# A change to a kernel

A Trainium2 kernel in Tile. Each change is traced through the code before it is run; then its result is given, and at the end why.

## The inputs

From the reference program:

~~~python
D_MODEL = 2048
BATCH = 1
SEQ = 256
DEPTH = 1
DEC_BATCH = 8
DEC_SEQ = 8
PAST_LEN = 2048
PAGE_SIZE = 128
D_SSM = D_MODEL // 2
SSM_GROUP = 16
N_SSM_GROUPS = D_SSM // SSM_GROUP
SSM_STATE = 64
D_CONV = D_MODEL // 2
CONV_WIDTH = 31
D_IN_PROJ = D_SSM + 2 * D_CONV + 2 * D_MODEL
N_EXPERT_GROUPS = 4
EXPERTS_PER_GROUP = 8
N_EXPERTS = N_EXPERT_GROUPS * EXPERTS_PER_GROUP
TOP_K_IN_GROUP = 2
D_EXPERT = D_MODEL // 8
ALPHA = (2 * DEPTH) ** 0.25
BETA = (8 * DEPTH) ** -0.25
LN_EPS = 1e-5
ADA_CHUNKS = 6
kernel_name = "gated_s5_conformer_hmoe_decoder_step"
_first_inputs = setup_inputs
_narrow_inputs = setup_inputs
~~~

The reference program's inputs, by name, type and shape:

~~~text
x_prompt: float32 [1, 256, 2048]
x_sample: float32 [8, 8, 2048]
c_prompt: float32 [1, 2048]
c_sample: float32 [8, 2048]
state_ssm_re: float32 [1, 8, 64, 64]
state_ssm_im: float32 [1, 8, 64, 64]
state_conv: float32 [1, 8, 30, 1024]
w_ada: float32 [1, 2048, 12288]
b_ada: float32 [1, 12288]
w_in: float32 [1, 2048, 7168]
ssm_a_re: float32 [1, 64, 64]
ssm_a_im: float32 [1, 64, 64]
ssm_log_dt: float32 [1, 64]
ssm_b_re: float32 [1, 64, 64, 16]
ssm_b_im: float32 [1, 64, 64, 16]
ssm_c_re: float32 [1, 64, 16, 64]
ssm_c_im: float32 [1, 64, 16, 64]
ssm_d: float32 [1, 1024]
w_s5_val: float32 [1, 1024, 2048]
w_s5_gate: float32 [1, 1024, 2048]
conv_w: float32 [1, 31, 1024]
conv_b: float32 [1, 1024]
conv_ln_g: float32 [1, 1024]
conv_ln_b: float32 [1, 1024]
w_conv_pw: float32 [1, 1024, 2048]
w_out: float32 [1, 2048, 2048]
ln1_g: float32 [1, 2048]
ln1_b: float32 [1, 2048]
moe_w_group: float32 [1, 2048, 4]
moe_b_group: float32 [1, 4]
moe_w_router: float32 [1, 2048, 32]
moe_b_router: float32 [1, 32]
moe_w_up: float32 [1, 32, 2048, 256]
moe_w_gate: float32 [1, 32, 2048, 256]
moe_w_down: float32 [1, 32, 256, 2048]
ln2_g: float32 [1, 2048]
ln2_b: float32 [1, 2048]
~~~

## The kernel

This version passes the check below. Parts that the changes do not touch are left out, as marked.

~~~python
import contextlib
import itertools
import math
import numpy as np
import concourse.bass as bass
import concourse.tile as tile
from concourse import mybir
F32 = mybir.dt.float32
F32R = mybir.dt.float32r
BF = mybir.dt.bfloat16
I32 = mybir.dt.int32
AF = mybir.ActivationFunctionType
OP = mybir.AluOpType
AX = mybir.AxisListType.X
PSUM = bass.MemoryType.PSUM
DRAM = bass.MemoryType.DRAM
D = 2048
KT = D // 128
SEQ = 256
NB = 8
TS = 8
T = SEQ + NB * TS
NS = 1 + NB
# ... lines 24 to 36 left out
TOK = ((0, 128), (128, 128), (256, 64))
# ... lines 38 to 60 left out
GROUPS, TILES, RARE = [], [], []
GBASE = [0] * NE
for _r in ORDER:
    GBASE[_r] = len(GROUPS)
    for _i, _k in enumerate(TILES_OF[_r]):
        if _i >= len(ALWAYS[_r]):
            RARE.append(len(TILES))
        TILES.append((_r, _k, len(GROUPS), 32 * (len(GROUPS) - GBASE[_r])))
# ... lines 69 to 72 left out
for _i, (_r, _k, _, _) in enumerate(TILES):
    if _i in RARE or _k == 4 or _r in FINS:
        continue
    if not PACKS or PACKS[-1][1] + 32 * _k > 128:
        PACKS.append([[], 0])
    assert PACKS[-1][1] % (32 * _k) == 0
    PACKS[-1][0].append((_i, PACKS[-1][1]))
    PACKS[-1][1] += 32 * _k
for _i, (_p, _) in enumerate(PACKS):
    for _t, _s in _p:
        PACK[_t] = _i, _s, _t == _p[-1][0]
C_ID, C_TAU, C_N = 0, 128, 192
R_TRI, R_IO, R_EI, R_31E, R_RG, R_G32, R_SEL = 0, 128, 256, 257, 289, 389, 489
R_SEQ = R_SEL + 8
R_CAP = R_SEQ + 3 * NS
R_N = R_CAP + NE
E_S1, E_S2, E_SEL, E_EI, E_GB, E_TK, E_RW, E_COL = 0, 32, 96, 160, 161, 162, 166, 168
E_N = E_COL + 4 * NT
def constants():
# ... lines 92 to 100 left out
    r[:, R_RG:R_RG + NG] = [k for k, _ in GROUPS]
    r[:, R_G32:R_G32 + NG] = [32 * g for _, g in GROUPS]
# ... lines 103 to 105 left out
    for i in range(2):
        r[:, R_SEQ + NS * i] = 1
    r[p[:64], R_SEQ + 2 * NS + 1 + p[:64] // TS] = 1
# ... lines 109 to 119 left out
    for t, (_, ng, g0, _) in enumerate(TILES):
        e[:, E_COL + t:E_N:NT] = g0 + np.arange(4) % ng
    return c, r, e
def bc(ap, shape):
    return ap.to_broadcast(shape)
def build(tc, A, O):
    nc = tc.nc
    V, S, GP, PE, SY = nc.vector, nc.scalar, nc.gpsimd, nc.tensor, nc.sync
    opened = []
    def pool(**k):
        cm = tc.tile_pool(**k)
        p = cm.__enter__()
        opened.append(cm)
# ... lines 133 to 136 left out
    _, dr = pool(name="dr", bufs=1, space=DRAM)
    _, pp = pool(name="pp", bufs=1, space=PSUM)
    _, p0 = pool(name="p0", bufs=1)
    cmr1, pr1 = pool(name="pr1", bufs=1, side="right")
    cmr2, pr2 = pool(name="pr2", bufs=1, side="right")
    cma, pa = pool(name="pa", bufs=1)
    def acc():
        return pp.tile([128, 512], F32, name="acc", tag="acc", bufs=4)
    def s5p(name="s5p"):
        return pp.tile([128, 512], F32, name=name, tag="s5p", bufs=2)
    def tpp(name="tpp"):
        return pp.tile([128, 512], F32, name=name, tag="tpp", bufs=1)
    def stg(name="stg", shape=(128, T), dt=F32):
        return pa.tile(list(shape), dt, name=name, tag="stg", bufs=7)
    def mm(out, l, r, a, b, skip=True):
        return PE.matmul(out, lhsT=l, rhs=r, start=a, stop=b, skip_group_check=skip)
    tt, ts, stt = V.tensor_tensor, V.tensor_scalar, V.scalar_tensor_tensor
    gt = GP.tensor_tensor
    kc = p0.tile([128, C_N], F32, name="kc")
    S.dma_start(out=kc, in_=A["kc"])
    ident = kc[:, C_ID:C_ID + 128]
    tau = kc[:, C_TAU:C_TAU + 64]
    ones = p0.tile([128, 128], F32, name="ones")
    GP.memset(ones, 1.0)
    ada = p0.tile([128, 96, NS], F32, name="ada", tag="ada")
# ... lines 162 to 167 stand in the diff
    xT_d = dr.tile([KT, 128, T], F32, name="xT_d")
    up_d = dr.tile([8, 128, PW], F32, name="up_d")
    gt_d = dr.tile([32, 128, T], F32, name="gt_d")
    B_d = dr.tile([2, 8, 128, 256], F32R, name="B_d")
    u_d = dr.tile([2, 8, 128, T], F32R, name="u_d")
    us_d = dr.tile([8, 128, T], F32, name="us_d")
    e_d = dr.tile([94, DS], F32, name="e_d")
    w_ada = A["w_ada"][0].rearrange("(k p) m -> p k m", p=128)
    w_in = A["w_in"][0].rearrange("(k p) m -> p k m", p=128)
    w_val = A["w_s5_val"][0].rearrange("(k p) m -> p k m", p=128)
    w_gat = A["w_s5_gate"][0].rearrange("(k p) m -> p k m", p=128)
    w_pw = A["w_conv_pw"][0].rearrange("(k p) m -> p k m", p=128)
# ... lines 180 to 197 stand in the diff
    PE.transpose(ps[:, 0:128], cN[:, 0:128], ident)
    PE.transpose(ps[:, 128:144], cN[:KT, 128:256], ident[:KT, :KT])
    V.tensor_copy(scT[:, :, 1:NS].rearrange("p k b -> p b k"), ps[:, 0:128].rearrange("p (b k) -> p b k", b=NB))
    V.tensor_copy(scT[:, :, 0], ps[:, 128:144])
    def bias_rows():
        bn = stg("bn")
        S.dma_start(out=bn[:96, :128], in_=A["b_ada"][0].rearrange("(k p) -> k p", p=128))
        ps = tpp()
        PE.transpose(ps[:, :96], bn[:96, :128], ident[:96, :96])
# ... lines 207 to 248 stand in the diff
        root = S.activation(tmp, v, AF.Sqrt)
        V.reciprocal(y, tmp)
        tt(tmp, y, y, op=OP.mult)
        tt(tmp, tmp, v, op=OP.mult)
        ts(tmp, tmp, -0.5, 1.5, op0=OP.mult, op1=OP.add)
        tt(y, y, tmp, op=OP.mult)
        return root
    xnT = [pr2.tile([128, 8, T], F32, name=f"xnT{h}", tag=("Y0", "Y1")[h]) for h in range(2)]
    sdb = p0.tile([128, T], F32, name="sdb", tag="sdb")
    def ln0():
        st = stg("st")
        mv = stg("mv")
        for i, (t0, n) in enumerate(TOK):
            for c in range(4):
                V.bn_stats(st[:n, 24 * i + 6 * c:24 * i + 6 * c + 6], xt[i][:n, 512 * c:512 * c + 512])
            V.bn_aggr(mv[:n, 2 * i:2 * i + 2], st[:n, 24 * i:24 * i + 24].rearrange("p (c s) -> p c s", s=6))
            rstd_(mv[:n, 2 * i + 1:2 * i + 2], mv[:n, 16 + i:17 + i], mv[:n, 8 + i:9 + i])
            ts(xt[i][:n], xt[i][:n], mv[:n, 2 * i:2 * i + 1], mv[:n, 8 + i:9 + i], op0=OP.subtract, op1=OP.mult)
# ... lines 267 to 269 left out
        for k in range(KT):
            ps = s5p()
            for i, (t0, n) in enumerate(TOK):
                PE.transpose(ps[:, t0:t0 + n], xt[i][:n, 128 * k:128 * k + 128], ident[:n, :n])
            S.copy(xnT[k // 8][:, k % 8, :], ps[:, :T])
            yield
        ps = tpp()
        for i, (t0, n) in enumerate(TOK):
            mm(ps[:, t0:t0 + n], bc(mv[:n, 24 + i:25 + i], [n, 128]), ident[:n, :n], True, True)
        V.tensor_copy(sdb, ps[:, :T])
        yield
    h_hi = pa.tile([128, KT, T], F32R, name="h_hi", tag="H0")
    h_lo = pa.tile([128, KT, T], F32R, name="h_lo", tag="H1")
    def modulate(out, src, gain, shift):
        ts(out[:, :SEQ], src[:, :SEQ], gain[:, 0:1], shift[:, 0:1], op0=OP.mult, op1=OP.add)
        o, s = (a[:, SEQ:T].rearrange("p (b t) -> p b t", b=NB) for a in (out, src))
        tt(o, s, bc(gain[:, 1:NS, None], [128, NB, TS]), op=OP.mult)
        tt(o, o, bc(shift[:, 1:NS, None], [128, NB, TS]), op=OP.add)
    def make_h(k):
        h = stg("h")[:, :T]
        modulate(h, xnT[k // 8][:, k % 8, :], ada[:, 16 + k, :], ada[:, k, :])
        S.copy(h_hi[:, k, :], h)
# ... lines 292 to 305 left out
        tt(out, out, c.bitcast(F32), op=OP.mult)
    def s5_setup():
        misc = pa.tile([128, 1280], F32, name="misc", tag="us")
        pr, vn, h0s = misc[:, 0:130], misc[:, 256:384], misc[:, 512:1024]
        GP.dma_start(out=pr[0:32, :128], in_=A["ssm_a_re"][0].rearrange("(q h) p -> q (h p)", h=2))
        GP.dma_start(out=pr[32:64, :128], in_=A["ssm_a_im"][0].rearrange("(q h) p -> q (h p)", h=2))
        GP.dma_start(out=pr[64:96, 128:130], in_=A["ssm_log_dt"][0].rearrange("(q h) -> q h", h=2))
        V.tensor_copy(pr[64:96, :128].rearrange("q (h p) -> q h p", h=2), bc(pr[64:96, 128:130, None], [32, 2, 64]))
        ps = tpp()
        PE.transpose(ps[:, :96], pr[:96, :128], ident[:96, :96])
        are, aim, ldt = sp[:, 0, :], sp[:, 1, :], sp[:, 2, :]
        V.tensor_copy(sp[:, 0:3, :], ps[:, :96].rearrange("p (a q) -> p a q", a=3))
        w = pa.tile([128, 16, 32], F32, name="w5", tag="mk")
# ... lines 319 to 322 left out
        tt(w[4], dt_, are, op=OP.mult)
        exp_(mag, w[4], w[2], w[3], wi)
        tt(phi, dt_, aim, op=OP.mult)
# ... lines 326 to 328 left out
        tt(w[5], phi, ph.bitcast(F32), op=OP.subtract)
        cos = pr1.tile([128, NQ, 64], F32, name="cos", tag="ta")
        sin = pr1.tile([128, NQ, 64], F32, name="sin", tag="tb")
        a = pr2.tile([128, NQ, 64], F32, name="ta_", tag="Wa")
        b = pr2.tile([128, NQ, 64], F32, name="tb_", tag="Wb")
        n = pr2.tile([128, NQ, 64], F32, name="tn_", tag="S")
        tb = bc(tau[:, None, :], [128, NQ, 64])
        tt(a, bc(ph.bitcast(F32)[:, :, None], [128, NQ, 64]), tb, op=OP.mult)
        yield 2400
        tt(b, bc(w[5][:, :, None], [128, NQ, 64]), tb, op=OP.mult)
        yield 2200
        tt(n, a, b, op=OP.add)
# ... lines 341 to 350 left out
        tt(a, a, b, op=OP.add)
# ... lines 352 to 366 left out
        tt(den, are, are, op=OP.mult)
        tt(t1, aim, aim, op=OP.mult)
        tt(den, den, t1, op=OP.add)
        V.reciprocal(den, den)
        tt(kre, abr, are, op=OP.mult)
        tt(t1, abi, aim, op=OP.mult)
        tt(kre, kre, t1, op=OP.add)
        tt(kre, kre, den, op=OP.mult)
        tt(kim, abi, are, op=OP.mult)
        tt(t1, abr, aim, op=OP.mult)
        tt(kim, kim, t1, op=OP.subtract)
        tt(kim, kim, den, op=OP.mult)
# ... lines 379 to 385 left out
        tt(bb, bN, kr, op=OP.mult)
        tt(t2, bN, ki, op=OP.mult)
# ... lines 388 to 410 left out
        cN = pr2.tile([128, 2, 8, 2, 64], F32, name="cN", tag="Wa")
        for r, nm in enumerate(("ssm_c_re", "ssm_c_im")):
            GP.dma_start(out=cN[:, r, :, 0, :], in_=A[nm][0].rearrange("(f g) k p -> (g k) f p", f=8))
        yield 0
        V.tensor_copy(cN[:, :, :, 1, :], cN[:, :, :, 0, :])
# ... lines 416 to 418 left out
        for r in range(2):
            for f4 in range(2):
                ps = tpp()
                for i in range(4):
                    PE.transpose(ps[:, 128 * i:128 * i + 128], cN[:, r, 4 * f4 + i].rearrange("p d k -> p (d k)"), ident)
                pv = ps.rearrange("p (j h k) -> p j h k", j=16, h=2)
                for h in range(2):
                    hs = slice(64 * h, 64 * h + 64)
# ... lines 427 to 429 left out
        for i, nm in enumerate(("ssm_d", "conv_b", "conv_ln_g", "conv_ln_b")):
            GP.dma_start(out=vn[8 * i:8 * i + 8, :128], in_=A[nm][0].rearrange("(k p) -> k p", p=128))
        for i, nm in enumerate(("ln1_g", "ln1_b")):
            GP.dma_start(out=vn[32 + 16 * i:48 + 16 * i, :128], in_=A[nm][0].rearrange("(k p) -> k p", p=128))
        ps = tpp()
        PE.transpose(ps[:, :64], vn[:64, :128], ident[:64, :64])
        V.tensor_copy(vT, ps[:, :64])
        cwn = pr2.tile([32, DS], F32, name="cwn", tag="Wb")
        GP.dma_start(out=cwn[:CW], in_=A["conv_w"][0])
        ps = tpp()
        pick = ident[:CW, 0:32].rearrange("p (r s) -> p s r", s=4)
# ... lines 441 to 448 left out
        V.tensor_reduce(oneh, ident.rearrange("p (a c) -> p c a", a=4), axis=AX, op=OP.add)
        yield 700
        h0 = p0.tile([128, 2, NB, NQ], F32, name="h0", tag="h0")
        cst["h0"] = h0
        for r, nm in enumerate(("state_ssm_re", "state_ssm_im")):
            v = A[nm][0].rearrange("b (q h) p -> (b q) (h p)", h=2)
# ... lines 455 to 457 left out
        ps = tpp()
        for i in range(4):
            PE.transpose(ps[:, 128 * i:128 * i + 128], h0s[:, 128 * i:128 * i + 128], ident)
        V.tensor_copy(h0.rearrange("p r b q -> p (r b q)"), ps)
        yield 500
    def split(raw_ap, n):
        hi = pa.tile([128, 1024], F32R, name="whi", tag="whi", bufs=2)
        lo = pa.tile([128, 1024], F32R, name="wlo", tag="wlo", bufs=2)
        with tc.high_priority(offset=100):
            S.copy(hi[:, :n], raw_ap)
# ... lines 468 to 473 left out
    def gemm(wv, c0, nk, xh, xl, evac):
        pss = []
        def load(k0):
            raw = raw_tile()
            SY.dma_start(out=raw.rearrange("p (k m) -> p k m", k=4), in_=wv[:, k0:k0 + 4, c0:c0 + 256])
            return split(raw, 1024)
        def prod(k0, hi, lo):
            if not pss:
                pss.extend(acc() for _ in range(2))
            for k4 in range(4):
                k = k0 + k4
# ... lines 485 to 490 left out
        for k0 in range(0, nk, 4):
            yield load, prod, k0
    class Side:
        def __init__(self, *g):
            self.g, self.debt = list(g), 0.0
        def give(self, ns):
            self.debt += ns
            while self.g and self.debt > 0:
                c = next(self.g[0], None)
                if c is None:
                    self.g.pop(0)
                else:
                    self.debt -= c
            if not self.g:
                self.debt = 0.0
        def flush(self):
            self.give(1e12)
    hh = (lambda k: h_hi[:, k, :]), (lambda k: h_lo[:, k, :])
    first = [acc() for _ in range(4)] + [s5p() for _ in range(2)]
    def k_outer(k):
        make_h(k)
        raw = raw_tile()
        SY.dma_start(out=raw[:, :768], in_=w_in[:, k, 0:768])
        hi, lo = split(raw[:, :768], 768)
        for m in range(6):
# ... lines 516 to 527 stand in the diff
                setup.give(800)
            else:
# ... lines 530 to 535 stand in the diff
    def ev_us(j, ps):
        uf = stg("uf")[:, :T]
        uh, ul = stg("uh", (128, T), F32R), stg("ul", (128, T), F32R)
        S.copy(uf, ps)
        S.dma_start(out=us_d[j], in_=uf)
        S.copy(uh, ps)
        tt(ul, ps, uh.bitcast(F32), op=OP.subtract)
        for x, part in enumerate((uh, ul)):
            sp_ = GP.dma_start(out=u_d[x, j], in_=part)
        if j == 7:
            with tc.issue_after(sp_.ins):
                for h in range(2):
                    GP.dma_start(out=xT_d[8 * h:8 * h + 8].rearrange("k p t -> p k t"), in_=xnT[h])
                GP.dma_start(out=O["conv_s"][0, :, 0:CW - 1 - TS], in_=A["state_conv"][0, :, TS:CW - 1])
    for m in range(6):
        ev_us(m, first[m][:, :T])
    uca, pds, later = {}, {}, []
    sc = A["state_conv"][0].rearrange("(i b) t c -> (b t) i c", i=2)
    def ev_ua(j, ps):
        c = j - 8
        uca[c] = stg("uca")
        S.copy(uca[c][:, :T], ps)
        pd = pds[c] = pr2.tile([128, PW], F32, name="pd", tag="pd", bufs=2)
        GP.dma_start(out=pd[:4 * (CW - 1), 32:288].rearrange("p (i c) -> p i c", i=2), in_=sc[:, :, 128 * c:128 * c + 128])
    def ev_ub(j, ps):
        c = j - 16
        s = stg("ucb")
# ... lines 563 to 565 left out
        def tail():
            ps_ = pd[:, PS:PS + NB * PB].rearrange("p (b t) -> p b t", b=NB)
            tp = tpp()
            for i in range(2):
                PE.transpose(tp[:, 120 * i:120 * i + 120], pd[:120, 32 + 128 * i:160 + 128 * i], ident[:120, :120])
            S.copy(ps_[:, :, 0:CW - 1], tp[:, :240].rearrange("p (b t) -> p b t", b=NB))
            S.copy(ps_[:, :, CW - 1:], a[:, SEQ:T].rearrange("p (b t) -> p b t", b=NB))
            S.copy(pd[:, CW - 1:PS], a[:, :SEQ])
# ... lines 574 to 576 left out
            tp = tpp()
            PE.transpose(tp[:94, :128], a[:, 226:320], ident)
            e = stg("uce")
            V.tensor_copy(e[:94, :128], tp[:94, :128])
            GP.dma_start(out=e_d[:, 128 * c:128 * c + 128], in_=e[:94, :128])
        later.append(tail)
    def ev_g(j, ps):
        s = stg("gt")
        S.activation(s[:, :T], ps, AF.Sigmoid)
        S.dma_start(out=gt_d[j - 24], in_=s[:, :T])
    y_hl = {}
    spare = {}
    def s5():
        cos, sin, Cl, h0 = (cst[k] for k in ("cos", "sin", "Cl", "h0"))
        mag, cm, sm = sp[:, 3, :], sp[:, 4, :], sp[:, 5, :]
        fp = p0.tile([128, 2, NQ], F32, name="fp")
        def load(ft):
            Bs = pr2.tile([128, 4, 2, 128], F32R, name="Bs", tag="Bq", bufs=1)
            us = pa.tile([128, 4, T], F32R, name="us", tag="us")
            for q in range(4):
                rows = slice(32 * q, 32 * q + 32)
# ... lines 598 to 603 left out
        spare["T"] = pr2.tile([128, 1920], F32, name="s5T", tag="T")
        spare["S"] = pr2.tile([128, 2048], F32, name="s5S", tag="S")
        tA, tB = (spare[k][:, :1280].rearrange("p (s q t) -> p s q t", s=5, q=4) for k in "TS")
        y_hl["hi"] = pr2.tile([128, 8, T], F32R, name="y_hi", tag="Y0")
        y_hl["lo"] = pr2.tile([128, 8, T], F32R, name="y_lo", tag="Y1")
        for b in range(4):
            q0 = 8 * b
            W = (pr2.tile([128, 5, 8, 64], F32, name="Wre", tag="Wa"),
                 pr2.tile([128, 5, 8, 64], F32, name="Wim", tag="Wb"))
            mk = pa.tile([128, 8, 64], F32, name="mk", tag="mk")
            V.tensor_copy(mk, bc(mag[:, q0:q0 + 8, None], [128, 8, 64]))
            V.memset(mk[:, :, 0:1], 0.0)
            yield 1600
            def tab(x, w, qs):
                if w == 0:
                    return bc(x[:, None, qs, :], [128, 4, 4, 64])
                return bc(x[:, qs, None, 0:TS], [128, 4, NB, TS])
# ... lines 621 to 624 left out
            for f in range(2):
                ft = 2 * b + f
                Bs, us = stack
                for j in range(4):
                    for r in range(2):
                        ps = s5p()
                        mm(ps[:, :T], Bs[:, j, r, :], us[:, j, :], True, True)
                        S.copy(W[r][:, :, 4 * f + j, :], ps[:, :T].rearrange("p (s t) -> p s t", s=5))
                if ft < 7:
                    stack = load(ft + 1)
                qs = slice(q0 + 4 * f, q0 + 4 * f + 4)
# ... lines 636 to 668 left out
            for r in range(2):
                ws = W[r][:, 4].rearrange("p q (s t) -> p q s t", s=NB)
                tv = t3[:, r, :64].rearrange("p (q s) -> p q s", q=8)
# ... lines 672 to 677 left out
            for f in range(2):
# ... lines 679 to 704 left out
                S.copy(y_hl["hi"][:, ft, :], yg[:, :T])
                tt(y_hl["lo"][:, ft, :], yg[:, :T], y_hl["hi"][:, ft, :].bitcast(F32), op=OP.subtract)
                yield 900
        for r, (np_, ns_) in enumerate((("re_p", "re_s"), ("im_p", "im_s"))):
            tp = tpp()
            e = stg("fe")
            PE.transpose(tp[:32, :128], fp[:, r, :], ident)
            V.tensor_copy(e[:32, :128], tp[:32, :128])
            GP.dma_start(out=O[np_][0, 0].rearrange("(q h) p -> q (h p)", h=2), in_=e[:32, :128])
            for i in range(2):
                tp = tpp()
                PE.transpose(tp[:, :128], h0[:, r, 4 * i:4 * i + 4, :].rearrange("p b q -> p (b q)"), ident)
                e = stg("fe")
                V.tensor_copy(e[:, :128], tp[:, :128])
# ... lines 719 to 722 left out
    wide = pa.tile([128, 4, 8, 32], F32, name="wide", tag="ct")
    vf = pa.tile([128, 8, T], F32, name="vf", tag="U")
    def conv():
        for c in range(8):
            gt(wide, bc(cwS[:, c, :, :, None], [128, 4, 8, 32]), bc(oneh[:, None, None, :], [128, 4, 8, 32]), op=OP.mult)
            for t0, n, o0, m in ((0, CW - 3 + SEQ, 0, SEQ), (PS, NB * PB - 2, SEQ, NB * TS)):
                xs = [spare[k][:, 1280 + 304 * i:1584 + 304 * i] for k in "TS" for i in range(2)]
                for j, x in enumerate(xs):
                    v = up_d[c, 32 * j:32 * j + 32, t0:t0 + n]
                    GP.dma_start(out=x[:, :n], in_=bass.AP(v.tensor, v.offset, [[1, 4]] + list(v.ap)))
                yield 3500
                ps, lead = s5p("cv"), None
                for r in range(8):
                    rows = slice(0, 128 if r < 7 else 96)
                    for j in (3, 0, 1, 2):
# ... lines 738 to 742 left out
                        with tc.issue_after(lead.ins) if lead else contextlib.nullcontext():
                            lead = mm(ps[32 * j:32 * j + 32, :m], wide[rows, j, r, :], x, r == 0, r == 7)
                S.activation(vf[:, c, o0:o0 + m], ps[:, :m], AF.Identity, bias=vT[:, 8 + c:9 + c])
                yield 2000
    def conv_norm():
# ... lines 748 to 750 left out
        ps = s5p()
        for c in range(8):
            mm(ps[:, :T], ones, vf[:, c, :], c == 0, c == 7)
        yield 4000
        mu = stg("cmu")[:, :T]
        ts(mu, ps[:, :T], 1.0 / DS, None, op0=OP.mult)
        ps = s5p()
        for c in range(8):
            tt(vf[:, c, :], vf[:, c, :], mu, op=OP.subtract)
            sq = stg("csq")[:, :T]
            S.activation(sq, vf[:, c, :], AF.Square)
            yield 450
            mm(ps[:, :T], ones, sq, c == 0, c == 7)
        yield 1500
        va, tm = stg("cva")[:, :T], stg("ctm")[:, :T]
# ... lines 766 to 770 left out
    def conv_out():
        rs = vv["rs"]
        v_ = pa.tile([128, 2, 8, T], F32R, name="vhl", tag="H1")
        vv["hi"], vv["lo"] = v_[:, 0], v_[:, 1]
        for c in range(8):
# ... lines 776 to 780 left out
            S.copy(hi, v)
# ... lines 782 to 784 left out
    def run_main(gens, sides=(), extra=None, before=None):
        def last():
            if ahead:
                prod, k0, hl, fn, sd, ev = ahead.pop()
# ... lines 789 to 791 left out
                later.clear()
                prod(k0, *hl)
                while due:
                    due.pop(0)()
                for x, ns in sd:
                    x.give(ns)
                if ev:
                    ev.give(1.0)
        for g in gens:
            for load, prod, k0 in g:
                hl = load(k0)
                last()
                ahead.append((prod, k0, hl, before, sides, extra))
                before = None
        if not gens:
            last()
# ... lines 808 to 828 stand in the diff
    def g2_step(n):
        for _ in range(n):
            next(g2s, None)
    side, cside = Side(), Side()
    SD = [(side, PACE["s5"]), (cside, PACE["conv"])]
    run_main([gemm(w_in, 768, KT, *hh, ev_us)])
    for i in range(4):
        run_main([gemm(w_in, 1024 + 256 * i, KT, *hh, ev_ua), gemm(w_in, 2048 + 256 * i, KT, *hh, ev_ub)], SD, ada_rest,
                 (lambda: side.g.append(s5())) if i == 0 else None)
    run_main([gemm(w_in, 3072 + 256 * i, KT, *hh, ev_g) for i in range(16)], SD, ada_rest,
             lambda: cside.g.extend((conv(), conv_norm())))
    m = pa.tile([128, KT, T], F32, name="m", tag="H0")
    m_hi, m_lo = [], []
    vh = (lambda k: vv["hi"][:, k, :]), (lambda k: vv["lo"][:, k, :])
    def ev_pw(j, ps):
        gc = stg("gc")[:, :T]
        GP.dma_start(out=gc, in_=gt_d[16 + j])
        tt(m[:, j, :], gc, ps, op=OP.mult)
    def flush_conv():
        cside.flush()
        cside.g.append(conv_out())
        cside.flush()
    run_main([gemm(w_pw, 256 * i, 8, *vh, ev_pw) for i in range(8)], SD, ada_rest, flush_conv)
    yy = (lambda k: y_hl["hi"][:, k, :]), (lambda k: y_hl["lo"][:, k, :])
    val = {}
    def ev_val(j, ps):
        val[j] = stg("val")
        S.copy(val[j][:, :T], ps)
    def ev_gate(j, ps):
        if not m_lo:
            m_hi.append(pa.tile([128, KT, T], F32R, name="m_hi", tag="H1"))
            m_lo.extend(pr.tile([128, 4, T], F32R, name=f"m_lo{i}", tag=t)
                        for i, (pr, t) in enumerate(((pr1, "ta"), (pr1, "tb"), (pr1, "tc"), (pr2, "Bq"))))
        s, gs = stg("sg"), stg("gs")
# ... lines 863 to 868 left out
        S.copy(m_hi[0][:, j, :], m[:, j, :])
        tt(m_lo[j // 4][:, j % 4, :], m[:, j, :], m_hi[0][:, j, :].bitcast(F32), op=OP.subtract)
    run_main([gemm(w, 256 * i, 8, *yy, ev) for i in range(8) for w, ev in ((w_val, ev_val), (w_gat, ev_gate))],
             SD, ada_rest, side.flush)
    r = pa.tile([128, KT, T], F32, name="r", tag="H0")
    xw = [pr2.tile([128, 512 * n], F32R, name=f"t_{t}", tag=t)
          for t, n in (("Wa", 5), ("Wb", 5), ("S", 4), ("Y0", 5), ("Y1", 5))]
    parts_of = [x[:, 512 * i:512 * i + 512] for x in xw for i in range(x.shape[1] // 512)]
    parts_of = [parts_of[6 * c:6 * c + 6] for c in range(4)]
    gTv = [x[5][:108].rearrange("p (kk f) -> p kk f", kk=4) for x in parts_of]
    kr = pa.tile([128, R_N], F32, name="kr", tag="us")
    w36 = pr2.tile([128, KT, 36], F32, name="w36", tag="pd", bufs=2)
    wg = pr2.tile([128, 1780], F32, name="wg", tag="T")
    wst = wg[:, 0:1024].rearrange("p (k c) -> p k c", k=KT)
    gp = wg[:, 1024:1600].rearrange("p (k a s) -> p k a s", k=KT, a=4)
    br, GWs = wg[0:1, 1600:1744], wg[:108, 1744:1780]
    gpx = xw[0][:, :KT * 108].rearrange("p (k c) -> p k c", k=KT)
    sums = p0.tile([128, 8], F32, name="sums")
    lg, lb = vT[:, 32:48], vT[:, 48:64]
    bal = p0.tile([128, KT], F32, name="bal")
    def prep():
        GP.dma_start(out=kr, in_=A["kr"])
        GP.dma_start(out=w36[:, :, 0:32], in_=A["moe_w_router"][0].rearrange("(k p) e -> p k e", p=128))
        GP.dma_start(out=w36[:, :, 32:36], in_=A["moe_w_group"][0].rearrange("(k p) e -> p k e", p=128))
        GP.dma_start(out=br[:, 108:140], in_=A["moe_b_router"])
        GP.dma_start(out=br[:, 140:144], in_=A["moe_b_group"])
# ... lines 895 to 898 left out
        sc = stg("sc")
# ... lines 900 to 902 left out
        ps = tpp()
        mm(ps[:, 0:1], ones, q[:, 0:1], True, True)
        ts(q[:, 1:2], ps[:, 0:1], 1.0 / D, None, op0=OP.mult)
        ts(bt, lb, q[:, 1:2], None, op0=OP.subtract)
        tt(gb, lg, bt, op=OP.mult)
        tt(b2, bt, bt, op=OP.mult)
# ... lines 909 to 916 left out
        mm(ps[:, 8:12], ones, q[:, 4:8], True, True)
        V.tensor_copy(sums[:, 0:4], ps[:, 8:12])
        s1, sh = ada[:, 64:80, :], ada[:, 48:64, :]
        tt(gp[:, :, 0, :], s1, bc(lg[:, :, None], [128, KT, NS]), op=OP.mult)
        tt(gp[:, :, 1, :], s1, bc(bt[:, :, None], [128, KT, NS]), op=OP.mult)
        V.tensor_copy(gp[:, :, 2, :], s1)
        V.tensor_copy(gp[:, :, 3, :], sh)
        gv = gp.rearrange("p k a s -> p k (a s)")
        S.copy(gpx[:, :, 0:36], gv)
        S.copy(gpx[:, :, 36:72], gv)
        tt(gpx[:, :, 72:108], gv, gpx[:, :, 0:36].bitcast(F32), op=OP.subtract)
        gx = gpx.bitcast(F32)
        for k4 in range(4):
            ps = tpp()
            for k in range(4):
                PE.transpose(ps[:108, 128 * k:128 * k + 128], gx[:, 4 * k4 + k, :], ident)
            S.copy(gTv[k4], ps[:108].rearrange("p (f kk) -> p kk f", kk=4))
        ps = tpp()
# ... lines 935 to 1013 left out
    rbp.append(pr2.tile([128, 4 * T], F32, name="rb", tag="Bq"))
# ... lines 1015 to 1028 left out
    def x1(i):
        t0, n = TOK[i]
# ... lines 1031 to 1048 left out
    SY.dma_start(out=ke[:, :E_N], in_=A["ke"])
# ... lines 1050 to 1059 left out
    for i, (t0, n) in enumerate(TOK):
# ... lines 1061 to 1070 left out
    tt(t1, mu, mu, op=OP.mult)
# ... lines 1072 to 1076 left out
    tt(i1, va, a1, op=OP.mult)
    stt(ez, mu, c_g, s_g, op0=OP.mult, op1=OP.subtract)
    tt(ez, ez, a1, op=OP.mult)
# ... lines 1080 to 1082 left out
    tt(t1, t1, mu, op=OP.mult)
    tt(t1, t1, s_ggr2, op=OP.add)
    tt(t1, t1, a1, op=OP.mult)
    stt(t2, mu, c_gb, s_gb, op0=OP.mult, op1=OP.subtract)
    stt(t1, t2, -2.0, t1, op0=OP.mult, op1=OP.add)
    tt(t1, t1, a1, op=OP.mult)
    ts(t1, t1, c_b2, 1.0 / D, op0=OP.add, op1=OP.mult)
    tt(t2, ez, ez, op=OP.mult)
    tt(va, t1, t2, op=OP.subtract)
# ... lines 1092 to 1095 left out
    tt(pcol, a1, a2, op=OP.mult)
# ... lines 1097 to 1110 left out
    for i, (t0, n) in enumerate(TOK):
# ... lines 1112 to 1115 left out
    for i, (t0, n) in enumerate(TOK):
# ... lines 1117 to 1130 left out
        tt(oh, x, bc(mx, [128, 3, n]), op=OP.is_lt)
        stt(oh, oh, 1000.0, pl, op0=OP.mult, op1=OP.add)
        V.tensor_reduce(ix, oh, axis=AX, op=OP.min)
        tt(oh, pl, bc(ix, [128, 3, n]), op=OP.is_equal)
# ... lines 1135 to 1138 left out
    tt(ge, gl, bc(gm, [128, 3, 4]), op=OP.subtract)
    S.activation(ge, ge, AF.Exp)
    el, es = cut(3, 4, 8), cut(3, 8)
# ... lines 1142 to 1147 left out
    tt(e2, m2, m1, op=OP.subtract)
# ... lines 1149 to 1209 left out
        tt(tm2, tmp, oh[c], op=OP.mult)
# ... lines 1211 to 1221 left out
        ps = acc()
        for i, (t0, n) in enumerate(TOK):
# ... lines 1224 to 1241 left out
    cmm, pm = pool(name="pm", bufs=1, reuse_waits="tile")
# ... lines 1243 to 1278 left out
    slot, lane, grp = cut(2, 3), cut(2, 3), cut(2, 3)
# ... lines 1280 to 1283 left out
    ol, rv = ov[:, 0:33], ov[:, 33:].rearrange("p (j a t) -> p a j t", j=4, a=3)
# ... lines 1285 to 1293 left out
        tt(grp, slot, lane, op=OP.subtract)
# ... lines 1295 to 1309 left out
    for c in range(4):
        tv = [x.rearrange("p (f kk) -> p kk f", kk=4) for x in parts_of[c][:5]]
        for h in range(2):
            for kk in range(4):
                ps = acc()
                for n, t in enumerate(tv):
                    mm(ps[:, :T], t[:, kk, :], oht[:, n // 2, T * h:T * h + T], n == 0, False)
                mm(ps[:, :T], gTv[c][:, kk, :], rso[h], False, True)
                (S.copy if (kk + h) % 2 else V.tensor_copy)(XS[:, 4 * c + kk, T * h:T * h + T], ps[:, :T])
# ... lines 1319 to 1330 left out
    cm2, pm2 = pool(name="pm2", bufs=1, side="right", reuse_waits="tile")
# ... lines 1332 to 1336 left out
    iota1 = p0.tile([128, T], F32, name="iota1", tag="sdb")
# ... lines 1338 to 1342 left out
    cla, clb = (p0.tile([128, n], F32, name=nm, tag=nm[2:]) for n, nm in ((256, "clsp"), (161, "clcwT")))
    hots = [(hots[0], cla[:, 128:]), (hots[1], clb[:, 33:])]
    oc, u = cla[:, :128].rearrange("p (j c) -> p j c", j=4), clb[:, :33]
    th = p0.tile([128, 33], F32, name="th", tag="bT")
    GP.iota(th, pattern=[[TS, 33]], base=SEQ + 1 - TS, channel_multiplier=0, allow_small_or_imprecise_dtypes=True)
    GP.memset(th[:, 0:1], 0.0)
    plo = p0.tile([128, 2, 256], F32R, name="plo", tag="h0")
    tidg = p0.tile([128, len(PACKS)], F32, name="tidg")
    wu = p0.tile([128, NT], F32, name="wu")
    tt(wu, wl[:, :NT], wl[:, NT:], op=OP.mult)
    todo = []
    def tick(n=1):
        for _ in range(min(n, len(todo))):
            todo.pop(0)[1]()
    def drain(kind):
        while any(k == kind for k, _ in todo):
            tick()
    def operands(t, xg):
        _, ng, g0, _ = TILES[t]
        for g in range(ng):
# ... lines 1363 to 1365 left out
            state[g % 2] = (V.tensor_copy if g % 2 == 0 else S.copy)(xg[:, :, 32 * g:32 * g + 32],
# ... lines 1367 to 1370 left out
    def up(t, ps, xg, k, w):
        ng = TILES[t][1]
        ksn = 4 // ng
        for g in range(ng):
            q = (k % ksn) * ng + g
            mm(ps[32 * q:32 * q + 32, :], xg[:, k, 32 * g:32 * g + 32], w, k < ksn, k >= KT - ksn)
    HS, HB = 20, 300
    def soon(rk):
        return tc.high_priority(offset=HB) if HB and ORDER.index(rk) >= HS else contextlib.nullcontext()
    def stage_a(tl, n):
        x = []
        for t in tl:
            rk, ng, _, _ = TILES[t]
            if rk in LATE:
                xg = late[t]["xg"]
            elif ng == 2:
                xg = operands(t, beside(64 * KT).rearrange("p (k l) -> p k l", k=KT))
            else:
                if ng == 4:
                    drain("b")
                xg = operands(t, pm2.tile([128, KT, 32 * ng], F32, name="xg", tag=f"xg{ng}", bufs=2 if ng == 1 else 1))
            x.append((t, s5p("up") if ng == 2 else tpp("up"), xg))
        if tl and rk == FINS[-3]:
            before_late()
        for k in range(KT):
# ... lines 1396 to 1398 left out
            if rk not in FINS:
                tick((k + 1) * n // KT - k * n // KT)
            elif k % 4 == 3:
                tick(FT if rk not in LATE else FL if rk == LATE[0] else (6, 5, 3, 2)[k // 4])
        return [ps for _, ps, _ in x]
    def masks(tids, n):
        hots.reverse()
        hot, cl = hots[0]
        for c, m, c1 in ((0, SEQ, 0), (SEQ, 64, SEQ + 64)):
            GP.tensor_scalar(hot[:n, c1:c1 + m], iota1[:n, c:c + m], tids[:n], None, op0=OP.is_equal)
        return hot, classes(tids, n, cl)
    def classes(tids, n, cl):
        GP.tensor_scalar(u[:n], th[:n], tids[:n], None, op0=OP.is_le)
        gt(oc[:n], u[:n, None, :32].to_broadcast([n, 4, 32]), u[:n, None, 1:].to_broadcast([n, 4, 32]), op=OP.subtract)
        ps = acc()
        mm(ps[:, :n], oc[:n].rearrange("p j c -> p (j c)"), ident[:n, :n], True, True)
        S.copy(cl[:, :n], ps[:, :n])
        return cl
# ... lines 1417 to 1430 stand in the diff
        S.copy(hi, v)
        tt(lo, v, hi, op=OP.subtract)
    def parts(o, p, zs, rows, start=True, stop=True):
        r = zs[p // 2][1]
        mm(o, rows[r], phi[r, p // 4, :], start, False)
        mm(o, rows[r], plo[r, p // 4, :], False, stop)
    def prompt(p, zs, hot, i):
        o = acc()
        parts(o[:, :256], p, zs, hot[:, 128 * i:128 * i + 128])
        x = x1tok[i][:, 256 * p:256 * p + 256]
        tt(x, x, o[:, :256], op=OP.add)
    def sample(p, zs, hot, so):
        h = p // 4
        one = zs[p // 2][1] != zs[(p // 2 + 2) % 4][1]
        if one or not h:
            so[0] = acc()
# ... lines 1447 to 1450 left out
    def spread(zs, hot, cl):
        so, ps = [None], [0, 4, 1, 5, 2, 6, 3, 7]
# ... lines 1453 to 1456 left out
        f = [lambda: gate(0, zs, cl)]
        for p, p1 in zip(ps, ps[1:] + [None]):
            if p1:
                f += [lambda p1=p1: gate(p1, zs, cl)]
# ... lines 1461 to 1469 left out
    def before_fin(t):
        hot, cl = masks(tid[:, t:t + 1], 128)
        gz = beside(1024)[:, 512:]
        gates(cl, gz)
        if not fx:
            fx.append(pm2.tile([128, D], F32, name="fx", tag="xg4", bufs=1))
            fx.append(pm2.tile([128, 2, 128], F32R, name="hx", tag="a4", bufs=1))
        hx = fx[1]
        GP.tensor_scalar(hx.rearrange("p a s -> p (a s)"), iota1[:, :256], 0.0, None, op0=OP.mult)
        for c in range(4):
            r, h = slice(32 * c, 32 * c + 32), c // 2
# ... lines 1481 to 1483 left out
    def put(o, lhs, r=slice(0, 128), start=True):
# ... lines 1485 to 1489 left out
    def adds(t, i, c):
        hot, hx, _ = fins[t]
        r = slice(32 * c, 32 * c + 32)
        lhs, r = (hot[r, 128 * i:128 * i + 128], r) if i < 2 else (hx[:, c, :], slice(0, 128))
        o = put(acc(), lhs, r)
# ... lines 1495 to 1498 left out
    def scale(t, pd):
        tt(z5, pd, fins[t][2], op=OP.mult)
        S.copy(hi5, z5)
        tt(lo5, z5, hi5, op=OP.subtract)
    def tile_of(rk):
        return next(t for t, x in enumerate(TILES) if x[0] == rk)
# ... lines 1505 to 1509 left out
        add = [lambda i=i, c=c: adds(t, i, c) for i in (2, 0, 1) for c in range(2 if i == 2 else 4)]
        return [lambda: scale(t, pd), *add[:2], lambda: before_fin(nxt), *add[2:]]
    def stage_b(t, ps, rare=None):
        rk, ng, g0, _ = TILES[t]
        sg = pm2.tile([128, FE], F32, name="sg", tag="sg", bufs=1)
        aT = pm2.tile([128, 2, 32 * ng], F32, name="aT", tag="aT", bufs=2)
# ... lines 1516 to 1520 left out
        elif rare:
            hot, cl = masks(tid[:, t:t + 1], 128)
            zs = [(beside(1024)[:, 512 * (c % ng):512 * (c % ng) + 512], slice(m_ * (c // ng), m_ * (c // ng) + m_))
                  for c in range(4)]
        elif ng == 4:
            hot, cl = masks(tid[:, t:t + 1], 128)
            z = pm2.tile([128, D], F32, name="zb", tag="xg4", bufs=1)
            zs = [(z[:, 512 * c:512 * c + 512], slice(0, 128)) for c in range(4)]
        else:
# ... lines 1530 to 1532 left out
            if last:
                hot, cl = masks(tidg[:, pi:pi + 1], s0 + m_)
# ... lines 1535 to 1636 left out
    def before_late():
# ... lines 1638 to 1672 left out
        steps = [lambda f=f, t=t: f(t) for t in (b, a) for f in (row, late_gates, places_)]
# ... lines 1674 to 1686 left out
    cols = ke[:, E_N:E_N + 32]
# ... lines 1688 to 1706 left out
        ps = acc()
# ... lines 1708 to 1728 left out
    def root(st):
        _, va, tmp, _, _ = small(st)
# ... lines 1731 to 1736 left out
        tt(tmp, rs, rs, op=OP.mult)
        tt(tmp, tmp, va, op=OP.mult)
        ts(tmp, tmp, -0.5, 1.5, op0=OP.mult, op1=OP.add)
        tt(rs, rs, tmp, op=OP.mult)
# ... lines 1741 to 1779 left out
        tt(z, pd, z, op=OP.mult)
# ... lines 1781 to 1789 left out
        L, same = late[t], fx[0][:, 768:896]
# ... lines 1791 to 1793 left out
        ps = acc()
# ... lines 1795 to 1807 left out
    def late_out(t):
        for o, i in ((O["y_s"].rearrange("b t (c n) -> (b t c) n", c=4), 1),
                     (O["y_p"].rearrange("o t (c n) -> (o t c) n", c=4), 0)):
            ins = GP.indirect_dma_start(
# ... lines 1812 to 1830 left out
        free.extend(w for w, _ in wts[rk][lo:hi])
        prefetch()
    held = []
    DF = 4
    prefetch()
    def when(i, thr, engines):
        _, cnt = nc.values_load_multi_w_load_instructions(
# ... lines 1838 to 1873 left out
        for t, ps in zip(tl, stage_a(tl, 16 if rk == FINS[0] else 0 if rk in FINS else SA if len(tl) == 1 else 0)):
# ... lines 1875 to 1905 left out
def kernel(**inputs):
# ... lines 1907 to 1911 left out
    A = {n[3:]: nc.dram_tensor(n, a.shape, mybir.dt.from_np(a.dtype), kind="ExternalInput").ap()
# ... lines 1913 to 1918 left out
~~~

## The check

Each version is built for the chip and then run in the instruction-level simulator with its race detector on. The run must end, and the outputs must be finite and agree with the reference within bounds. A version can fail by a data race, a semaphore race, a deadlock, NaN or inf, wrong values, a read of memory that it has not written, or a refusal by the build. The simulator fills memory that was never written with NaN and refuses most reads of bytes that still belong to an earlier tile. Tile gives a tile its slot at its first write; tiles of one tag take their slots in the order in which the code first writes them, while other ready work may be reordered; a deadlock over slots is found when the kernel is built.

## Change 1, to the kernel above

~~~diff
--- before.py
+++ after.py
@@ -162,6 +162,10 @@
     scT = p0.tile([128, KT, 32], F32, name="scT", tag="scT")
     bT = p0.tile([128, 96], F32, name="bT", tag="bT")
     vT = p0.tile([128, 64], F32, name="vT")
+    g2row = p0.tile([128, 2, 256], F32, name="g2row")
+    pair = g2row[:, 0, 0:64]
+    pv_ = ident.rearrange("p (a h s) -> p a h s", a=2, h=2)
+    tt(pair.rearrange("p (a s) -> p a s", a=2), pv_[:, :, 0], pv_[:, :, 1], op=OP.add)
     cwS = p0.tile([128, 8, 4, 8], F32, name="cwS", tag="cwT")
     oneh = p0.tile([128, 32], F32, name="oneh")
     sp = p0.tile([128, 8, 32], F32, name="sp", tag="sp")
@@ -180,18 +184,17 @@
     w_out = A["w_out"][0].rearrange("(k p) m -> p k m", p=128)
     def raw_tile():
         return pa.tile([128, 1024], F32, name="raw", tag="raw", bufs=4)
-    xt = []
-    for i, (t0, n) in enumerate(TOK):
-        x = pr2.tile([128, D], F32, name=f"xt{i}", tag=("Wa", "Wb", "S")[i])
-        if i < 2:
-            SY.dma_start(out=x, in_=A["x_prompt"][0, t0:t0 + n])
-        else:
-            SY.dma_start(out=x[:n], in_=A["x_sample"].rearrange("b s d -> (b s) d"))
-        xt.append(x)
+    cN = pa.tile([128, 256], F32, name="cN", tag="stg", bufs=7)
+    SY.dma_start(out=cN[:, 0:128], in_=A["c_sample"].rearrange("b (k p) -> (b k) p", p=128))
+    SY.dma_start(out=cN[:KT, 128:256], in_=A["c_prompt"].rearrange("b (k p) -> (b k) p", p=128))
+    xt = [pr2.tile([128, D], F32, name=f"xt{i}", tag=("Wa", "Wb", "S")[i]) for i in range(3)]
+    def x_load():
+        for i, (t0, n) in enumerate(TOK):
+            if i < 2:
+                SY.dma_start(out=xt[i], in_=A["x_prompt"][0, t0:t0 + n])
+            else:
+                SY.dma_start(out=xt[i][:n], in_=A["x_sample"].rearrange("b s d -> (b s) d"))
     GP.memset(scT, 0.0)
-    cN = stg("cN")
-    S.dma_start(out=cN[:, 0:128], in_=A["c_sample"].rearrange("b (k p) -> (b k) p", p=128))
-    S.dma_start(out=cN[:KT, 128:256], in_=A["c_prompt"].rearrange("b (k p) -> (b k) p", p=128))
     S.activation(cN[:, 0:128], cN[:, 0:128], AF.Silu)
     S.activation(cN[:KT, 128:256], cN[:KT, 128:256], AF.Silu)
     ps = tpp()
@@ -207,42 +210,42 @@
         V.tensor_copy(bT, ps[:, :96])
         for part in (1, 4):
             V.tensor_scalar(bT[:, 16 * part:16 * part + 16], bT[:, 16 * part:16 * part + 16], 1.0, None, op0=OP.add)
-    def ada_set(cols, n, tok_major=None):
-        ps = tok_major[0] if tok_major else pp.tile([128, 512], F32, name="adp", tag="adp", bufs=1)[:, :n]
-        kk = 256 // n
-        runs = []
-        for j, c in enumerate(cols):
-            if runs and runs[-1][0] + n * runs[-1][2] == c:
-                runs[-1][2] += 1
-            else:
-                runs.append([c, j, 1])
-        for k0 in range(0, KT, kk):
-            raw = raw_tile()
-            rv = raw.rearrange("p (k g n) -> p k g n", k=kk, g=4)
-            for c, j, m in runs:
-                SY.dma_start(out=rv[:, :, j:j + m, :].rearrange("p k g n -> p k (g n)"),
-                             in_=w_ada[:, k0:k0 + kk, c:c + m * n])
-            for k in range(kk):
-                for j in range(4):
-                    mm(ps[32 * j:32 * j + 32, :n], scT[:, k0 + k, :], rv[:, k, j, :],
-                       k0 + k == 0, k0 + k == KT - 1 and not tok_major)
+    def four(ops):
+        lead = mm(*ops[0])
+        with tc.issue_after(lead.ins):
+            for x in ops[1:]:
+                mm(*x)
+    more = [pa.tile([128, 2560], F32, name="rawu", tag="U")[:, 1024 * i:1024 * i + 1024] for i in range(2)]
+    more.append(pa.tile([128, 1024], F32, name="rawc", tag="ct"))
+    begun = itertools.count()
+    def ada_load(cols, k):
+        i = next(begun) % 8
+        raw = more[i // 2] if i % 2 and i < 7 and len(more) else raw_tile()
+        if cols[1] == cols[0] + 512:
+            SY.dma_start(out=raw, in_=w_ada[:, k, cols[0]:cols[0] + 1024])
+        else:
+            for a, c in enumerate(cols):
+                SY.dma_start(out=raw[:, 512 * a:512 * a + 512], in_=w_ada[:, k, c:c + 512])
+        return raw
+    def ada_set(cols):
+        ps = pp.tile([128, 512], F32, name="adp", tag="adp", bufs=1)
+        for k in range(0, KT, 2):
+            raws = [ada_load(cols, k + h) for h in range(2)]
+            four([(ps[64 * a + 32 * h:64 * a + 32 * h + 32, :], scT[:, k + h, :], raws[h][:, 512 * a:512 * a + 512],
+                   k == 0, k == KT - 2) for h, a in ((1, 1), (0, 0), (0, 1), (1, 0))])
             yield
-        if tok_major:
-            for j, c in enumerate(cols):
-                mm(ps[32 * j:32 * j + 32, :n], ones[0:1, 0:32], tok_major[1][0:1, c - 5 * D - tok_major[2]:c - 5 * D - tok_major[2] + n], False, True)
             yield
-            return
-        es = [stg("ae")[:, :128] for i in range(n // 128)]
+        es = [stg("ae")[:, :256] for i in range(2)]
         for i, e in enumerate(es):
-            S.copy(e, ps[:, 128 * i:128 * i + 128])
+            S.copy(e, ps[:, 256 * i:256 * i + 256])
         yield
-        for i, e in enumerate(es):
-            tp = tpp()
-            PE.transpose(tp[:, :128], e, ident)
-            tv = tp[:, :128].rearrange("p (g s) -> p g s", g=4)
-            for j, c in enumerate(cols):
-                f = c // 128 + i
-                tt(ada[:, f, :], tv[:, j, :NS], bc(bT[:, f:f + 1], [128, NS]), op=OP.add)
+        tp = tpp()
+        for i in range(4):
+            mm(tp[:, 64 * i:64 * i + 64], es[i // 2][:, 128 * (i % 2):128 * (i % 2) + 128], pair, True, True)
+        tv = tp[:, :256].rearrange("p (i a s) -> p a i s", i=4, a=2)
+        for a, c in enumerate(cols):
+            f = c // 128
+            tt(ada[:, f:f + 4, :], tv[:, a, :, :NS], bc(bT[:, f:f + 4, None], [128, 4, NS]), op=OP.add)
         yield
     def rstd_(v, tmp, y):
         ts(v, v, EPS, None, op0=OP.add)
@@ -516,12 +519,14 @@
             mm3(first[m][:, :T], hi[:, 128 * m:128 * m + 128], lo[:, 128 * m:128 * m + 128],
                 hh[0](k), hh[1](k), k == 0, k == KT - 1)
     setup, norm = Side(s5_setup()), ln0()
-    next(norm)
     for q in range(4):
-        for i, _ in enumerate(ada_set([D + 512 * q, D + 512 * q + 256, 512 * q, 512 * q + 256], 256)):
+        for i, _ in enumerate(ada_set([D + 512 * q, 512 * q])):
             if q == 0:
                 if i == 2:
+                    x_load()
+                if i == 3:
                     bias_rows()
+                    next(norm)
                 if 6 <= i < 15:
                     next(norm, None)
                     next(norm, None)
@@ -530,6 +535,7 @@
                 if i % 4 == 3 and i < 16:
                     k_outer(4 * q - 4 + i // 4)
                 setup.give(1100)
+    more.clear()
     for k in range(12, 16):
         k_outer(k)
     setup.flush()
@@ -808,21 +814,30 @@
     def chain(*gs):
         for g in gs:
             yield from g
-    g2row = p0.tile([128, 2, 256], F32, name="g2row")
     def ada_g2():
         psg = pp.tile([128, 512], F32, name="adp", tag="adp", bufs=1)
-        for i in range(2):
-            brow = raw_tile()
-            SY.dma_start(out=brow[0:1], in_=A["b_ada"][0:1, 5 * D + 1024 * i:5 * D + 1024 * i + 1024])
-            yield from ada_set([5 * D + 1024 * i + 256 * j for j in range(4)], 256,
-                               (psg[:, 256 * i:256 * i + 256], brow, 1024 * i))
+        for k in range(KT + 1):
+            raws = []
+            for i in range(2):
+                raw, c = raw_tile(), 5 * D + 1024 * i
+                if k < KT:
+                    SY.dma_start(out=raw, in_=w_ada[:, k, c:c + 1024])
+                else:
+                    SY.dma_start(out=raw[0:1], in_=A["b_ada"][0:1, c:c + 1024])
+                raws.append(raw)
+            r = slice(0, 128 if k < KT else 1)
+            four([(psg[32 * j:32 * j + 32, :], scT[:, k, :] if k < KT else ones[0:1, 0:32],
+                   raws[j // 2][r, 512 * (j % 2):512 * (j % 2) + 512], k == 0, k == KT) for j in (3, 0, 1, 2)])
+            if k < KT:
+                yield
+                yield
         S.copy(g2row.rearrange("p i n -> p (i n)"), psg)
         yield
     PACE = dict(s5=2100, conv=1700)
     def steps(g, cost):
         for _ in g:
             yield cost
-    ada_rest = Side(steps(chain(*[ada_set([p * D + 1024 * i + 256 * j for j in range(4)], 256)
+    ada_rest = Side(steps(chain(*[ada_set([p * D + 1024 * i, p * D + 1024 * i + 512])
                                   for p in (2, 4, 3) for i in range(2)]), 1.3))
     g2s = ada_g2()
     ada_last = Side(steps(g2s, 2.4))
@@ -1417,14 +1432,14 @@
     def gates(cl, gz):
         gp = [acc() for h in range(2)]
         for p in range(8):
-            j = slice(32 * (p % 4), 32 * (p % 4) + 32)
-            mm(gp[p % 2][32 * (p // 2):32 * (p // 2) + 32, :256], cl[j, :32], g2row[j, p // 4, :], True, True)
+            j = slice(32 * (p // 2), 32 * (p // 2) + 32)
+            mm(gp[p % 2][j, :256], cl[j, :32], g2row[j, p % 2, :], True, True)
         for h in range(2):
             S.copy(gz[:, 256 * h:256 * h + 256], gp[h][:, :256])
     def gate(p, zs, cl):
         z, r = zs[p // 2]
-        j, ps = slice(32 * (p % 4), 32 * (p % 4) + 32), acc()
-        mm(ps[r, :256], cl[j, :r.stop - r.start], g2row[j, p // 4, :], True, True)
+        j, ps = slice(32 * (p // 2), 32 * (p // 2) + 32), acc()
+        mm(ps[r, :256], cl[j, :r.stop - r.start], g2row[j, p % 2, :], True, True)
         v = z[r, 256 * (p % 2):256 * (p % 2) + 256]
         hi, lo = phi[r, p // 4, :], plo[r, p // 4, :]
         tt(v, v, ps[r, :256], op=OP.mult)
~~~

### Trace

1. The diff, in order.
 - `g2row` moves up into `p0`; its first 64 columns become `pair`, written by a VectorE add over `ident`.
 - `cN` is declared directly (tag `stg`, bufs 7) and loaded on SY; the `xt` loads move into `x_load()`.
 - `ada_set` is rewritten. It takes two 512-column chunks, two k per trip, four quadrants of the `adp` bank, and `pair` replaces the transpose. `four`, `more`, `begun` and `ada_load` are new, and `more` uses tags `U` and `ct`.
 - In the `q` loop `x_load()` runs at i == 2, `bias_rows()` and `next(norm)` at i == 3, and `more.clear()` follows the loop.
 - `ada_g2` lays out `psg` as 512 columns per quadrant; `ada_rest` gets new column lists.
 - `gates` and `gate` index `g2row` by `p // 2` and `p % 2`.

2. `pair`. Does it add the right rows? `pv_[:, :, 0]` is identity columns 64a+s and `pv_[:, :, 1]` is columns 64a+32+s. So `pair[p, 32a+s]` is 1 at p = 64a+s and at p = 64a+32+s. `ada_set` writes chunk a, parity h at partitions 64a+32h. The matmul with `es` as stationary gives the sum of both parities for chunk a, column s. The output column is 64i+32a+s, and `"p (i a s) -> p a i s"` reads it so. Values hold. `pair` is written before any reader, from `kc`, which its DMA fills.

3. PSUM flags in `ada_set`. Start is `k == 0` and each of the four products has its own quadrant 2a+h. The Trainium skill says `first_mm` clears the bits of the bank in the written quadrants only, so the four groups are independent. In `tp`, four matmuls with start True share a bank, but each is a single product that overwrites its own columns; nothing accumulates there afterwards. That is sound.

4. Yields. The loop has 8 trips with two yields each, then two more: 18. The former body gave 16 trips and two more at n = 256. The positions i == 2, i == 3, `6 <= i < 15` are all reached. `x_load()` precedes `next(norm)`, so `xt` is written in code before `bn_stats`. `bias_rows` precedes the `bT` read at the end of `ada_set`.

5. `g2row` layout. Quadrant j receives `raws[j // 2]`, columns 512*(j % 2), that is, gate columns 512j to 512j+511. Block p of 256 then sits in quadrant p // 2, half p % 2. `g2row[j, p % 2, :]` with j = 32*(p // 2) reads exactly that, and `cl` rows come from the same quadrant. The bias row is the trip k == KT with `ones[0:1, 0:32]`, K = 1. It agrees.

6. Staging tiles. The line is `more = [pa.tile([128, 2560], F32, name="rawu", tag="U")[:, 1024 * i:1024 * i + 1024] for i in range(2)]`. The `pa.tile` call stands in the element expression, so it runs once per i. There are therefore two tiles of tag `U`: call them U0, of which columns 0:1024 are used, and U1, of which columns 1024:2048 are used. `pa` is `bufs=1` and no `bufs` is given, so tag `U` has one slot. Its 2560 columns equal `vf`'s 8*320, so space is unchanged. `rawc` has 1024 columns, the same as `wide`.

7. Which loads use them? Run `begun` in the first `ada_set` (q = 0):
 - k = 0: load 0 takes `raw_tile()`; load 1 has i = 1 and takes `more[0]`, U0.
 - k = 2: load 2 takes raw; load 3 has i = 3 and takes `more[1]`, U1.
 - k = 4: load 4 takes raw; load 5 takes `more[2]`, `rawc`.
 - k = 6: loads 6 and 7 are raw, since `i < 7` fails at 7.
 - k = 8: load 8 takes raw; load 9 has i = 1 again and takes U0.
 - k = 10: load 11 takes U1 again.
 The alternation goes on through all four q, until `more.clear()`.

8. Can U1 get the slot? U0 is first written by load 1 and gets the only `U` slot. U1's first write is load 3, so it needs U0 released. A release depends on every accessor of the tile, and U0's accessors include load 9 and the matmuls of k = 8 with h = 1, and later ones.

9. Could load 9 and its matmuls run ahead of load 3, so that U0 finishes first? Load 9's DMA may perhaps be moved, after the k = 0 matmuls have read U0. Its consumers, h = 1, write `ps[64 * a + 32:64 * a + 64, :]`, partitions 32-63 and 96-127 of the one `adp` tile. The k = 2 matmuls with h = 1 read U1 and write exactly those partitions and columns. Both accumulate in the same tile, so write-after-write ordering puts the k = 8 pair after the k = 2 pair. The k = 2 pair needs load 3, load 3 needs the slot, the slot needs U0's release, and the release needs the k = 8 pair. The cycle closes with no schedule out of it.

10. Does another line break the cycle? `more.clear()` only drops Python references after the accesses were traced. `len(more)` is 3 throughout the loop, so the branch is always taken. Later `ada_set` calls in `ada_rest` find `more` empty and use raw tiles, but by then U0 and U1 have been interleaved many times. Nothing printed gives `U` a second buffer.

11. Remaining places, briefly. In `four`, `issue_after(lead.ins)` adds edges only on later matmuls of the same engine, so there is no cycle from it. `raw` has four buffers and a trip needs at most two. `ada_g2` needs two per trip. `S.copy` into `g2row` overwrites `pair`, and the printed lines queue it through `g2s`, whose call sites are left out; that stays unsettled and would only matter later.

12. Weighing: the arithmetic of `pair`, the quadrant layout and the gate indices hold. The two `rawu` tiles in a one-slot tag, used alternately inside a single accumulation, form a slot cycle on every schedule. It is met when the kernel is built, before any value could be checked. The forecast is a deadlock over the `U` slot.

Verdict before the run: it deadlocks (chance of passing: 4 in 100).

### Result

The version deadlocked.

~~~text
DeadlockException: Deadlock detected!
Tile rawu_107 (needed by I-176, InstDMACopy from kernel.py::228) is waiting for a slot of tag 'U' of pool 'pa' (bufs=1); all of that tag's slots are held by rawu_106.
Tile raw_283 (needed by I-284, InstDMACopy from kernel.py::228) is waiting for a slot of tag 'raw' (without tag= or offset=, a tile's tag is its name) of pool 'pa' (bufs=4); all of that tag's slots are held by raw_173, raw_236, raw_245, raw_248.
Tile th_10782 (needed by I-10783, InstIota from kernel.py::1362) is waiting for a slot of tag 'bT' of pool 'p0' (bufs=1); all of that tag's slots are held by bT_78.
Tile mk_2976 (needed by I-2977, InstTensorCopy from kernel.py::620) is waiting for a slot of tag 'mk' (without tag= or offset=, a tile's tag is its name) of pool 'pa' (bufs=1); all of that tag's slots are held by mk_1779.
If the tiles on a line above must be live at the same time, raise bufs= for their tag or give some of them another tag.
  line 1930, in kernel: with tile.TileContext(nc, schedule_with_timeline_sim=True) as tc:
~~~

## Trying a fix

Steps 6 to 9 found it: `rawu_106` is U0, holding the one slot of tag `U`; `rawu_107` is U1, and I-176 is load 3's DMA. The `raw`, `bT` and `mk` lines are waits behind it. One tile with two slices is needed.

~~~diff
--- before.py
+++ after.py
@@ -216,5 +216,6 @@
             for x in ops[1:]:
                 mm(*x)
-    more = [pa.tile([128, 2560], F32, name="rawu", tag="U")[:, 1024 * i:1024 * i + 1024] for i in range(2)]
+    rawu = pa.tile([128, 2560], F32, name="rawu", tag="U")
+    more = [rawu[:, 1024 * i:1024 * i + 1024] for i in range(2)]
     more.append(pa.tile([128, 1024], F32, name="rawc", tag="ct"))
     begun = itertools.count()
~~~

Both halves now belong to one tile that takes slot `U` once; load 9 waits for the readers of load 1's columns, not for those of the other half, and `vf` follows after the last use. The size stays 2560 columns. Quadrants, `pair` and gate indices were traced as sound. The remaining risk is a hidden second fault: the order of `xt` against `s5_setup` in tags `Wa`, `Wb`, `S`, or a left-out reader of `g2row`. Passing is likely. Chance of passing: 87 in 100.

The patched version passed the check.

The run confirms the cure: with one `rawu` tile the build ends and the outputs meet the check, though the patched version was not run on a chip. No order beyond the buffers' own reuse is added, and nothing of the change is given up. That the `bT` and `mk` lines are waits behind the fault rested partly on left-out lines; the pass fits it. The second faults feared in the forecast did not show.

## Why change 1 failed

The deciding rule is that a tile is released only after all its accessors, and that tiles of one tag share its `bufs` slots. It comes from Tile. Before the change `ada_set` loaded its weights through `raw_tile()` alone, whose tiles are used and left in turn, so `ada_set` put no tile of tag `U` before `vf`.

On a chip. The build stops while the instructions are being ordered, so no program exists and nothing reaches a chip.

The trace in hindsight. Step 6 decided the case by noticing that the `pa.tile` call sits in the element expression; steps 7 to 9 hold as well.

Step 11 left one doubt open because the `g2s` call sites are left out: the overwrite of `pair` by the copy into `g2row`. The patched version keeps that copy, as it keeps the new layout of `g2row` and the gate indices, and it met the check.

To carry over. When a change carves several staging buffers from one tile, count how many times the `tile()` call itself runs: inside a comprehension it makes one tile per element. If the tag has one slot and a later use of the first tile must come after a use of the second, as in the alternating accumulation here, the second tile can never get the slot.
